# A change to a kernel

A Trainium2 kernel in raw Bass. Each change is traced through the code before it is run; then its result is given, and at the end why.

## The inputs

From the reference program:

~~~python
D_MODEL = 1024
BATCH = 1
SEQ = 256
DEPTH = 2
D_CONV = D_MODEL // 2
D_POOL = D_MODEL // 2
CONV_K = 31
POOL_WINDOWS = (2, 4, 8, 16)
N_POOL_GROUPS = len(POOL_WINDOWS)
POOL_GROUP = D_POOL // N_POOL_GROUPS
POOL_OUT_GROUP = D_MODEL // N_POOL_GROUPS
N_BRANCHES = 2
D_IN = 2 * D_CONV + D_POOL + N_BRANCHES * D_MODEL
N_EXPERT_GROUPS = 4
EXPERTS_PER_GROUP = 8
N_EXPERTS = N_EXPERT_GROUPS * EXPERTS_PER_GROUP
TOP_K = 2
D_EXPERT = D_MODEL // 4
N_MOD = 6
EPS = 1e-6
HEAD_DIM = 64
DIFF_HEADS = 4
DIFF_VDIM = 2 * HEAD_DIM
SB_HEADS = 8
DIFF_WIDTH = DIFF_HEADS * DIFF_VDIM
SB_WIDTH = SB_HEADS * HEAD_DIM
MIX_WIDTH = DIFF_WIDTH + SB_WIDTH
DIFF_QK = DIFF_HEADS * 2 * HEAD_DIM
SB_QK = SB_HEADS * HEAD_DIM
IN_WIDTH = 2 * DIFF_QK + DIFF_WIDTH + 2 * SB_QK + SB_WIDTH
Q_BLOCK = 128
PEER_HEADS = 8
N_KEYS = 128
N_EXPERTS_2 = N_KEYS * N_KEYS
PEER_TOPK = 16
HALF_Q = 128
QUERY_DIM = 2 * HALF_Q
TOKEN_CHUNK = 128
DEEPNORM_ALPHA = (2.0 * DEPTH) ** 0.25
LN_EPS = 1e-5
def setup_inputs(seed=0):
    out = dict(first_inputs(seed))
    for name, value in second_inputs(seed + 1).items():
        if name != "x":
            out[name + "_2"] = value
    return out
def setup_inputs(seed=0):
    import zlib
    import numpy as np
    out = dict(_drawn_inputs(seed))
    spreads = {}
    factors = {'conv_b': 3.312,
     'conv_ln_g': 2.701,
     'conv_ln_b': 4.582,
     'b_conv_out': 3.813,
     'b_router_group': 4.485,
     'b_router_expert': 4.693,
     'subln_g_2': 5.442}
    for name, (base, spread) in spreads.items():
        noise = np.random.default_rng([zlib.crc32(name.encode()), seed]).standard_normal(out[name].shape)
        drawn = base * np.exp(spread * noise) if base else spread * noise
        out[name] = __import__('jax').numpy.asarray(drawn.astype(out[name].dtype))
    for name, factor in factors.items():
        out[name] = (out[name] * factor).astype(out[name].dtype)
    return out
~~~

## The kernel

This version passes the check below. Parts that the changes do not touch are left out, as marked.

~~~python
import math
from contextlib import ExitStack
import concourse.bass as bass
import numpy as np
from concourse import mybir
F32 = mybir.dt.float32
BF16 = mybir.dt.bfloat16
F32R = mybir.dt.float32r
U32 = mybir.dt.uint32
I32 = mybir.dt.int32
ALU = mybir.AluOpType
ACT = mybir.ActivationFunctionType
AX = mybir.AxisListType
P = 128
D = 1024
T = 256
L = 2
KC = D // P
TH = T // P
CK = 31
DCONV = 512
CC = DCONV // P
# ... lines 23 to 25 left out
TOP = 2
EPS1, EPS2 = 1e-6, 1e-5
HD = 64
DH, SH = 4, 8
PH, PTOP, NK = 8, 16, 128
# ... lines 31 to 34 left out
SLOTS = 3
TILE = 2048
# ... lines 37 to 40 left out
J_CONV = J_POOL + POOL_T
J_OUT = J_CONV + CONV_T
# ... lines 43 to 49 stand in the diff
J_U = J_KEY + KEY_T
J_V = J_U + U_T
TILES2 = J_V + U_T
TILES = L * (TILES1 + TILES2)
LIN2_T = IN2_T + WO_T + WQ_T
# ... lines 55 to 61 stand in the diff
MOE_ORDER = []
for _p in range(MOE_PAIRS + 1):
# ... lines 64 to 66 left out
MOE_ROUNDS = len(MOE_ORDER) // MOE_SLOTS
AT_TOKEN, AT_WEIGHT, AT_EXPERT, AT_N = 0, 1, 2, 32
# ... lines 69 to 72 left out
ADA_SLOTS = 4
ADA_STEP = 2
assert ADA_GROUPS * 4 * ADA_N == 6 * D
# ... lines 76 to 81 stand in the diff
UN_WO, UN_WQ, UN_SC, UN_U = 12, 16, 24, 32
UNITS2 = UN_U + U_T
# ... lines 84 to 86 left out
def columns(parts):
    at, out = 0, {}
# ... lines 89 to 92 left out
COL1, NCOL1 = columns([("norm_g", KC), ("b_ada", 6 * KC), ("conv_w", CC * CK), ("conv_b", CC),
                       ("ln_g", CC), ("ln_b", CC), ("b_out", KC), ("pool_scale", KC), ("ffn_g", KC),
                       ("router_w", KC * NR), ("router_b", NR)])
COL2, NCOL2 = columns([("subln_g", 1), ("keep", 1), ("lambda_init", 1), ("ln1_g", KC), ("ln1_b", KC),
                       ("ln2_g", KC), ("ln2_b", KC), ("lam_q", 2 * HD), ("lam_k", 2 * HD)])
COLC, NCOLC = columns([("final_g", KC), ("c", KC)])
def program(nc, w_ada, wstream, w_moe, x_in, params1, params2, consts, inv_count, out):
    ctx = ExitStack()
    with ctx:
        def sb(name, shape, dt=F32):
            return ctx.enter_context(nc.sbuf_tensor(name, shape, dt))
        def sem(name):
            return ctx.enter_context(nc.semaphore(name))
        slot = [sb(f"slot{i}", [P, TILE]) for i in range(SLOTS)]
        w_hi = [sb(f"w_hi{i}", [P, HALF], F32R) for i in range(2)]
        w_lo = [sb(f"w_lo{i}", [P, HALF], F32R) for i in range(2)]
        arena = sb("arena", [P, NK, T])
        xT = sb("xT", [P, KC, T])
        iota = sb("iota", [P, 2 * T])
        ident = sb("ident", [P, P])
# ... lines 113 to 140 stand in the diff
        act_lo = [x_parts[:, 1, b, :] for b in range(2)]
        def par(t, cols, name):
# ... lines 143 to 146 left out
        def flat(at, n):
            return arena[:, at:at + n, :].rearrange("p a b -> p (a b)")
# ... lines 149 to 159 left out
        PPAD = [flat(77 + 5 * i, 5)[:, 0:CC * (T + 16)].rearrange("p (c t) -> p c t", c=CC) for i in range(4)]
        PLD = area(97, 4)
# ... lines 162 to 170 left out
        PICK = flat(16, 8).rearrange("p (q h s) -> p q h s", q=TOP, h=TH)
        XS = flat(24, 18).rearrange("p (k s) -> p k s", k=KC)
# ... lines 173 to 179 stand in the diff
        Y_HI, Y_LO = w_lo[0], w_lo[1]
        DQ, DK, SQT, SKT = area(0, 4), area(4, 4), area(8, 4), area(12, 4)
        DV = flat(16, 4).rearrange("p (h n) -> p h n", h=TH)
        SV = flat(20, 4).rearrange("p (h n) -> p h n", h=TH)
# ... lines 184 to 186 left out
        ATT = [area(40 + i, 1) for i in range(2)]
# ... lines 188 to 198 left out
        LN_STD, LN_SCALE, LN_SHIFT = (flat(8, 1)[:, 40 + 8 * i:42 + 8 * i] for i in range(3))
# ... lines 200 to 219 left out
        acc = ctx.enter_context(nc.psum_tensor("acc", [P, 4, 512], F32))
        duo = ctx.enter_context(nc.psum_tensor("duo", [P, 2, 512], F32))
        lin = [ctx.enter_context(nc.psum_tensor(f"lin{i}", [P, 512], F32))[:, :] for i in range(LB - 1)]
# ... lines 223 to 229 left out
        slot_free = [sem(f"slot_free{i}") for i in range(SLOTS)]
# ... lines 231 to 249 left out
        values_done = sem("values_done")
        lin_free = sem("lin_free")
        stat_in, stat_out = sem("stat_in"), sem("stat_out")
        var_ready, std_ready = sem("var_ready"), sem("std_ready")
        h_ready = sem("h_ready")
# ... lines 255 to 261 stand in the diff
        tok_turned, tok_hi, tok_lo = sem("tok_turned"), sem("tok_hi"), sem("tok_lo")
# ... lines 263 to 269 stand in the diff
        y_lo_ready, spread_done = sem("y_lo_ready"), sem("spread_done")
# ... lines 271 to 275 left out
        sc_done, smax_ready, e_ready = sem("sc_done"), sem("smax_ready"), sem("e_ready")
        att_ready, tr_done, tr_out = sem("att_ready"), sem("tr_done"), sem("tr_out")
# ... lines 278 to 281 left out
        spv_done, spv_hi, mixt_hi = sem("spv_done"), sem("spv_hi"), sem("mixt_hi")
# ... lines 283 to 290 stand in the diff
        final_ready, stored = sem("final_ready"), sem("stored")
# ... lines 292 to 300 left out
        def _(sp):
# ... lines 302 to 308 left out
            def block1_tile(l, j):
                s = j % SLOTS
                turn = l * (TILES1 // SLOTS) + j // SLOTS
                sp.wait_ge(slot_free[s], turn + 1)
                sp.dma_start(slot[s][:, :], wstream[turn * SLOTS + s]).then_inc(w_loaded[s], 16)
            def stream(first, n):
                with sp.Fori(0, n) as i:
                    for s in range(SLOTS):
                        sp.wait_ge(slot_free[s], first + i + 1)
                        sp.dma_start(slot[s][:, :], wstream[(first + i) * SLOTS + s]).then_inc(w_loaded[s], 16)
# ... lines 319 to 328 stand in the diff
                for n in range(first, first + ADA_SLOTS):
                    ada_tile(n)
                for j in range(SLOTS, TILES1):
                    block1_tile(l, j)
                    at = first + ADA_SLOTS + ADA_STEP * (j - SLOTS)
                    for n in range(at, min(at + ADA_STEP, last)):
                        ada_tile(n)
# ... lines 336 to 353 stand in the diff
            pool.dma_start(xT[:, :, :], x_in[:, :, :]).then_inc(x_loaded, 16)
            pool.dma_start(par1[:, 0:NCOL1], params1[0]).then_inc(par1_loaded, 16)
            pool.dma_start(invc[:, :, :], inv_count[:, :, :]).then_inc(inv_loaded, 16)
# ... lines 357 to 408 left out
        def _(pe):
# ... lines 410 to 419 left out
            def linear(count, j, rhs, unit, base_unit):
# ... lines 421 to 428 left out
                last.then_inc(slot_free[j % SLOTS], 1)
            for s in range(SLOTS):
                pe.sem_inc(slot_free[s], 1)
            for s in range(MOE_SLOTS):
                pe.sem_inc(moe_free[s], 1)
            pe.sem_inc(half_done, 2)
# ... lines 435 to 441 stand in the diff
            zero_row = zeros[:, 0:1].to_broadcast([P, 512])
# ... lines 443 to 445 left out
            def close_acc(done):
                for b in range(4):
                    last = mm(acc[:, b, :], zeros[:, :], zero_row, start=False, stop=True)
                last.then_inc(done, 1)
            def half_tile(rings, c, j0, pairs, outs, closed, x_low=None, x_first=False):
                pe.wait_ge(hi_ready, pairs * 2 + c + 1)
                hi, lo = w_hi[c % 2], w_lo[c % 2]
                def add(out_, w, x, start, stop):
                    a, b = (x, w) if x_first else (w, x)
                    return mm(out_, a, b, start=start, stop=stop)
                for out_, terms in outs:
                    for i, (cols_, x) in enumerate(terms):
                        add(out_, hi[:, cols_], x[0], start=(closed and i == 0), stop=False)
                if x_low is not None:
                    pe.wait_ge(*x_low)
                for out_, terms in outs:
                    for cols_, x in terms:
                        last = add(out_, hi[:, cols_], x[1], start=False, stop=False)
                last.then_inc(hi_used, 1)
                if c % 2 == 0:
                    pe.wait_ge(split_ready, pairs + c // 2 + 2)
                else:
                    j = j0 + c // 2
                    pe.wait_ge(slot_free[j % SLOTS], rings + j // SLOTS + 2)
                for out_, terms in outs:
                    for i, (cols_, x) in enumerate(terms):
                        last = add(out_, lo[:, cols_], x[0], start=False, stop=(closed and i == len(terms) - 1))
                last.then_inc(half_done, 1)
            def gather_bank(k):
                return acc[:, k % 7, :] if k % 7 < 4 else lin[k % 7 - 4]
            def whole_x(k):
                return slice(k * P, (k + 1) * P), (x_hi[:, k, :], x_lo[:, k, :])
# ... lines 478 to 650 left out
            with pe.Fori(0, L) as l:
                rings = l * (TILES2 // SLOTS) + L * (TILES1 // SLOTS)
                units = l * UNITS2 + BASE2
                stat0 = l * 4 + (L * 4 + 1)
                pairs = l * PAIRS2
                def split_linear(t):
# ... lines 657 to 684 stand in the diff
                    return slice((hh % 2) * HD, (hh % 2 + 1) * HD)
                def sb_scores(hh):
                    if hh >= 2:
                        pe.wait_ge(zs_ready, l * SH + hh - 1)
                    bank, r, c = sb_bank[hh % 2], sb_rows(hh), hh // 2
                    mm(bank[:, 0:T], SKT[r, c, 0:P], SQT[r, c, :], start=True, stop=True)
                    mm(bank[:, T:SW], SKT[r, c, P:T], SQT[r, c, P:T], start=True, stop=True).then_inc(z_done, 1)
                def sb_sums(hh):
# ... lines 693 to 698 left out
                    mm(bank[:, T:SW], later[:, :], LS[:, hh, T:SW], start=True, stop=True).then_inc(sums_done, 1)
                def sb_values(w4):
                    for q in range(2):
                        pe.wait_ge(ww_ready, l * (SH // 2) + (2 * w4 + q + 1))
                        for hh in (4 * w4 + 2 * q, 4 * w4 + 2 * q + 1):
                            o, c = sb_bank[w4][sb_rows(hh), :], hh // 2 % 2
                            mm(o[:, c * T:(c + 1) * T], SV[:, 0, hh * HD:(hh + 1) * HD], WW[:, hh, 0:T],
                               start=True, stop=False)
# ... lines 707 to 713 stand in the diff
                for d in range(8):
                    b, h = divmod(d, DH)
# ... lines 716 to 721 stand in the diff
                    for kb in range(b + 1):
                        last = nc.tensor.transpose(lin[d % 2][:, kb * P:(kb + 1) * P],
# ... lines 724 to 729 stand in the diff
                    last = mm(o[:, P:T], DV[:, 1, h * P:(h + 1) * P], ATT_T[:, h, 1, P:T], start=False, stop=True)
# ... lines 731 to 776 left out
                pe.wait_ge(lin_free, units + UN_SC + LB)
                w = loaded(rings, J_KEY)[:, :].rearrange("p (s n) -> p s n", s=HP)
                for s in range(8):
                    th, q = divmod(s, 4)
                    pe.wait_ge(lin_free, units + UN_SC + s + 1)
                    for a in range(4):
                        hp = 4 * q + a
                        last = mm(lin[(UN_SC + s) % LB][:, a * P:(a + 1) * P], QT[:, hp, th * P:(th + 1) * P],
# ... lines 785 to 798 stand in the diff
                        a = q * TH + th
# ... lines 800 to 821 stand in the diff
                    for a in range(2):
                        outs = token_outs(lambda th: (act_hi[a][:, th * P:(th + 1) * P],
# ... lines 824 to 833 left out
        def _(act):
            A = nc.scalar.activation
            def gather_bank(k):
# ... lines 837 to 843 stand in the diff
                act.wait_ge(hi_used, number + c + 1)
                if c % 2 == 0:
                    act.wait_ge(split_ready, pairs + c // 2 + 1)
                else:
                    act.wait_ge(slot_free[(j - 1) % SLOTS], rings + (j - 1) // SLOTS + 2)
# ... lines 849 to 854 stand in the diff
                act.wait_ge(half_done, number + 2)
            def unit1(l, u):
# ... lines 857 to 867 left out
                return lin[u % LB]
            def unit2(l, u):
# ... lines 870 to 877 stand in the diff
                    tile_through(count, J_KEY)
                return lin[u % LB]
            def root(value, src, dst):
                act.wait_ge(var_ready, value)
                A(dst, src, ACT.Sqrt).then_inc(std_ready, 1)
            act.sem_inc(lin_free, LB)
# ... lines 884 to 972 left out
            with act.Fori(0, L) as l:
                units = l * UNITS2 + BASE2
                rings = l * (TILES2 // SLOTS) + L * (TILES1 // SLOTS)
# ... lines 976 to 991 stand in the diff
                    root(L * 3 + 1 + l * 2 + n + 1, LN_STD, LN_STD)
                    act.wait_ge(ln_scaled, l * 2 + n + 1)
                    A(ZN[:, 1, :], acc[:, 2:4, :].rearrange("p b n -> p (b n)"), ACT.Identity,
                      scale=LN_SCALE[:, 1:2], bias=LN_SHIFT[:, 1:2]).then_inc(far_ready, 1)
                    g, b = par(par2, COL2, name_g), par(par2, COL2, name_b)
                    for k in range(KC):
                        act.wait_ge(ln_turned, l * 8 + n * 4 + k // 2 + 1)
                        last = A(xT[:, k, :], turned_bank(k // 2)[:, k % 2 * T:(k % 2 + 1) * T], ACT.Identity,
                                 scale=g[:, k:k + 1], bias=b[:, k:k + 1])
# ... lines 1001 to 1012 left out
                def move(d):
                    b, h = divmod(d, DH)
                    act.wait_ge(tr_done, l * 8 + d + 1)
                    A(ATT_T[:, h, 0:b + 1, b * P:(b + 1) * P],
                      lin[d % 2][:, 0:(b + 1) * P].rearrange("p (k q) -> p k q", k=b + 1),
                      ACT.Copy).then_inc(tr_out, 1)
                def sb_decay(hh):
                    act.wait_ge(zs_ready, l * SH + hh + 1)
                    A(LS[:, hh], ZS[:, hh], ACT.Abs)
# ... lines 1022 to 1026 left out
                def sb_weights(q):
                    pair = slice(2 * q, 2 * q + 2)
                    act.wait_ge(wl_ready, l * SH + (2 * q + 2))
                    A(WW[:, pair], WW[:, pair], ACT.Exp).then_inc(ww_ready, 1)
                for d in range(8):
                    soft(d)
# ... lines 1033 to 1040 stand in the diff
                for q in range(2):
                    last = A(DSQ[:, 2 * q:2 * q + 2], lin[q][:, :].rearrange("p (c t) -> p c t", c=2), ACT.Square)
# ... lines 1043 to 1046 left out
                A(DRS, accT[:, 0:4, :], ACT.Ln, scale=1.0 / (2 * HD), bias=EPS_COL).then_inc(dln_ready, 1)
                act.drain()
                A(DRS, DRS, ACT.Exp, scale=-0.5).then_inc(drs_ready, 1)
                for q in range(4):
                    sb_weights(q)
                for w4 in range(2):
# ... lines 1053 to 1061 stand in the diff
                        high_part(rings, 2 * (J_WQ + j) + 2, 0, pairs)
                        high_part(rings, 2 * (J_WQ + j) + 3, 0, pairs)
                    else:
                        high_part(rings, 0, J_U, pairs + LIN2_T)
                    A(QT[:, 2 * j:2 * j + 2], unit2(l, UN_WQ + j)[:, :].rearrange("p (c t) -> p c t", c=2),
                      ACT.Copy).then_inc(lin_free, 1)
# ... lines 1068 to 1073 left out
                def gelu(j, i):
                    halves_done(pairs * 2 + i * 6 + (2 * j + 2))
                    A(arena[:, bass.ds(i * 6 + 2 * j, 2), :],
                      lin[(UN_U + j) % LB][:, :].rearrange("p (c t) -> p c t", c=2), ACT.Gelu).then_inc(lin_free, 1)
                def u_steps(i):
                    for s in range(SLOTS):
                        high_part(rings + i, 2 * s + 1, J_U, pairs + i * 3)
                        high_part(rings + i, 2 * s + 2, J_U, pairs + i * 3)
                        gelu(s, i)
# ... lines 1083 to 1088 left out
                A(BE, BE, ACT.Exp).then_inc(be_ready, 1)
                gelu_table()
# ... lines 1091 to 1119 stand in the diff
            act.wait_ge(final_ready, 1)
# ... lines 1121 to 1123 left out
        def _(dve):
            V = nc.vector
            TT, TS, STT = V.tensor_tensor, V.tensor_scalar, V.scalar_tensor_tensor
# ... lines 1127 to 1148 left out
            def low_part(c, j, number, arena_col=None):
                dve.wait_ge(hi_ready, number + c + 1)
                if arena_col is not None:
                    TT(act_lo[c % 2].unsqueeze(1), arena[:, bass.ds(arena_col, 1), :], act_hi[c % 2].bitcast(F32).unsqueeze(1),
                       ALU.subtract).then_inc(act_lo_ready, 1)
                dve.wait_ge(half_done, number + c + 1)
                TT(w_lo[c % 2][:, :], slot[j % SLOTS][:, (c % 2) * HALF:(c % 2 + 1) * HALF], w_hi[c % 2][:, :].bitcast(F32),
                   ALU.subtract).then_inc(slot_free[j % SLOTS] if c % 2 else split_ready, 1)
# ... lines 1157 to 1472 left out
            def ln_split(done):
                for j in range(4):
                    dve.wait_ge(x_chunks, done + j + 1)
                    last = split_x(xT, slice(2 * j, 2 * j + 2))
                return last
            with dve.Fori(0, L) as l:
                units = l * UNITS2 + BASE2
                stat0 = l * 4 + (L * 4 + 1)
                root0 = l * 2 + (L * 3 + 1)
# ... lines 1482 to 1488 stand in the diff
                TT(LAM_PRODUCTS, lq, par(par2, COL2, "lam_k"), ALU.mult)
# ... lines 1490 to 1499 left out
                def shifted(d):
                    b, h = divmod(d, DH)
# ... lines 1502 to 1508 stand in the diff
                    V.tensor_reduce(rsm[:, a:a + 2], s[:, :, 0:kv], AX.X, ALU.max)
                    dve.drain()
                    TS(rsm[:, a:a + 2], rsm[:, a:a + 2], -1.0, None, ALU.mult).then_inc(smax_ready, 1)
                def combined(d):
                    b, h = divmod(d, DH)
                    kv = (b + 1) * P
# ... lines 1515 to 1528 left out
                def sb_softplus(q):
                    pair = slice(2 * q, 2 * q + 2)
                    dve.wait_ge(l1_ready, l * (SH // 2) + (q + 1))
                    STT(LS[:, pair], ZS[:, pair], 0.0, LS[:, pair], ALU.max, ALU.add).then_inc(sp_ready, 1)
# ... lines 1533 to 1536 left out
                for d in range(8):
                    shifted(d)
# ... lines 1539 to 1544 stand in the diff
                sb_softplus(1)
# ... lines 1546 to 1558 left out
                TT(x_lo[:, 0:4, :], MIXT[:, 0:4], x_hi[:, 0:4, :].bitcast(F32), ALU.subtract).then_inc(mixt_split, 1)
                for w4 in range(2):
                    dve.wait_ge(spv_hi, l * 2 + w4 + 1)
                    c = slice(4 + 2 * w4, 6 + 2 * w4)
# ... lines 1563 to 1569 stand in the diff
                for c in range(2 * J_WQ + 2, 2 * LIN2_T):
                    low_part(c, c // 2, number)
                number = l * (2 * PAIRS2) + 2 * LIN2_T
# ... lines 1573 to 1649 left out
                for th in range(TH):
                    TT(picks[:, 2, th, :].rearrange("p (h j) -> p h j", h=PH), BE[:, th],
# ... lines 1652 to 1685 stand in the diff
                for c in range(U_T // SLOTS * 6, 2 * U_T):
# ... lines 1687 to 1691 left out
def kernel(**inputs):
# ... lines 1693 to 1705 left out
    at = 0
    def put(t):
        nonlocal at
        stream[at:at + t.shape[0], :, 0:t.shape[2]] = t
        at += t.shape[0]
    def halved(t):
        return t.reshape(-1, P, KC, 2, P).transpose(0, 1, 3, 2, 4).reshape(-1, P, TILE)
    for l in range(L):
        put(k_tiles(f["w_in"][l], [0, 2, 1, 3] + list(range(4, 14))))
        put(f["pool_w"][l].transpose(1, 0, 2).reshape(1, P, -1))
        put(f["w_conv_out"][l].reshape(CC, P, 2, 512).transpose(2, 1, 0, 3).reshape(2, P, -1))
# ... lines 1717 to 1723 stand in the diff
        u = f["expert_u_2"][l].reshape(P, U_T, 2, KC, P)
# ... lines 1725 to 1728 left out
    par1 = np.stack([np.concatenate([
# ... lines 1730 to 1764 left out
~~~

## The check

Each version is built for the chip and then run in the instruction-level simulator with its race detector on. The run must end, and the outputs must be finite and agree with the reference within bounds. A version can fail by a data race, a semaphore race, a deadlock, NaN or inf, wrong values, a read of memory that it has not written, or a refusal by the build. The simulator fills memory that was never written with NaN and refuses most reads of bytes that still belong to an earlier tile.

## Change 1, to the kernel above

~~~diff
--- before.py
+++ after.py
@@ -43,7 +43,8 @@
 TILES1 = J_OUT + OUT_T
 MEAN_AT, VAR_AT = 10, 12
 IN2_T, WO_T, WQ_T, KEY_T, U_T = 12, 4, 8, 1, NK // 2
-VALUE_TILES = (4, 5, 10, 11)
+QK_T = 8
+VALUE_TILES = range(QK_T, IN2_T)
 J_WO = IN2_T
 J_WQ = J_WO + WO_T
 J_KEY = J_WQ + WQ_T
@@ -55,7 +56,9 @@
 PAIRS2 = LIN2_T + 2 * U_T
 CAP = 64
 WINDOWS = 2 * T + CAP
-MOE_SLOTS = 9
+MOE_SLOTS = 13
+MOE_HOME, MOE_RING, MOE_X = 9, 2, 2
+assert MOE_HOME + MOE_RING + MOE_X == MOE_SLOTS
 OVER = 7
 STEPS = NE + OVER
 MOE_PAIRS = (STEPS + 1) // 2
@@ -76,6 +79,17 @@
 assert TILES1 % SLOTS == 0 and TILES2 % SLOTS == 0
 HEAD = 13
 G4 = T // 4
+HOTS = 2
+C_TAIL = 2 * SLOTS * HEAD
+C_GATES = C_TAIL + 3
+GROUPS_AT = {}
+for _g in range(G4):
+    GROUPS_AT.setdefault(C_GATES + _g // 4 * 3 + (0, 1, 2, 2)[_g % 4], []).append(_g)
+assert max(GROUPS_AT) == 2 * U_T
+def tokens_gated(tile):
+    return 4 * sum(len(gs) for c, gs in GROUPS_AT.items() if c <= 2 * tile + 2)
+def columns_filled(c):
+    return (c - 3) // 2 * 2 + 2
 LB = 3
 UN_POOL, UN_CONV, UN_OUT, UN_ROUT = 14, 18, 22, 26
 UNITS1 = 27
@@ -113,28 +127,28 @@
         ones = sb("ones", [P, P])
         later = sb("later", [P, P])
         zeros = sb("zeros", [P, P], BF16)
-        par1 = sb("par", [P, max(NCOL1, NCOL2)])
+        par1 = sb("par", [P, max(NCOL1, NCOL2 + T)])
         par2 = par1
         cst = sb("cst", [P, NCOLC])
         c_act = sb("c_act", [P, KC])
-        c_wide = sb("c_wide", [P, KC, 32])
         mods = sb("mods", [P, L * 6 * KC])
         mod = sb("mod", [P, 6 * KC])
         gain = sb("gain", [P, 2 * KC])
-        picksT = sb("picksT", [P, 3, T])
-        invc = sb("invc", [P, CC, T])
-        attr = sb("attr", [P, TH, TOP, AT_N])
+        slotsT = iota[:, P:3 * P].bitcast(BF16).rearrange("p (q t) -> p q t", q=2)
+        gatesT = par1[:, NCOL2:NCOL2 + T]
         expect = sb("expect", [P, MOE_PAIRS])
         table = sb("table", [P, STEPS + 1 + OVER + 1], I32)
         slot_w = sb("slot_w", [P, 2])
         lamb = sb("lamb", [P, 16])
         rsm = sb("rsm", [P, 16])
         REGION = nc.sbuf_usable_end // 32 * 32 - 4 * 2 * KC * T
-        assert nc.sbuf_base <= REGION
         x_parts = nc.alloc_sbuf_tensor_at("x_parts", [P, 2, KC, T], F32R, offset=REGION)
-        HOTS = 3
-        hot = nc.alloc_sbuf_tensor_at("hot", [P, HOTS, 2, 4, P], F32, offset=REGION)
-        gated_hot = nc.alloc_sbuf_tensor_at("gated_hot", [P, 2, 4, P], F32, offset=REGION + 4 * HOTS * 8 * P)
+        SHARED = REGION - 4 * HOTS * 8 * P
+        assert nc.sbuf_base <= SHARED
+        hot = nc.alloc_sbuf_tensor_at("hot", [P, HOTS, 2, 4, P], F32, offset=SHARED)
+        invc = nc.alloc_sbuf_tensor_at("invc", [P, CC, T], F32, offset=SHARED)
+        c_wide = nc.alloc_sbuf_tensor_at("c_wide", [P, KC, 32], F32, offset=SHARED + 4 * CC * T)
+        attr = nc.alloc_sbuf_tensor_at("attr", [P, TH, TOP, AT_N], F32, offset=SHARED + 4 * (CC * T + KC * 32))
         ada_home = nc.alloc_sbuf_tensor_at("ada_home", [P, 2, TILE], F32, offset=REGION)
         x_hi, x_lo = x_parts[:, 0], x_parts[:, 1]
         act_hi = [x_parts[:, 0, b, :] for b in range(2)]
@@ -173,7 +187,8 @@
         XW = [flat(42 + 4 * b, 4).rearrange("p (k s) -> p k s", k=KC) for b in range(2)]
         XA = flat(50, 3)[0:AT_N, 0:WINDOWS]
         RT2 = flat(53, 3)
-        moe_slot = [flat(56 + 8 * i, 8) for i in range(MOE_SLOTS)]
+        moe_slot = [flat(56 + 8 * i, 8) for i in range(MOE_HOME)] + [slot[i][:, :] for i in range(MOE_RING)]
+        moe_slot += [ada_home[:, i, :] for i in range(MOE_X)]
         XTOK = [x_parts[:, q].rearrange("p k t -> p (k t)") for q in range(2)]
         PICKS = w_hi[0][:, :].rearrange("p (h s) -> p h s", h=TH)
         SPREAD = [w_hi[1][:, b * T:(b + 1) * T] for b in range(2)]
@@ -255,7 +270,7 @@
         pooled_ready, mixed_ready = sem("pooled_ready"), sem("mixed_ready")
         cvn_ready, cvs_ready = sem("cvn_ready"), sem("cvs_ready")
         h2_ready = sem("h2_ready")
-        h2_split, mixt_split, x3_split = sem("h2_split"), sem("mixt_split"), sem("x3_split")
+        mixt_split, x3_split = sem("mixt_split"), sem("x3_split")
         rl_ready, re_ready = sem("rl_ready"), sem("re_ready")
         moe_loaded = [sem(f"moe_loaded{i}") for i in range(MOE_SLOTS)]
         moe_free = [sem(f"moe_free{i}") for i in range(MOE_SLOTS)]
@@ -263,7 +278,7 @@
         onehot_ready, counted = sem("onehot_ready"), sem("counted")
         picks_ready, attr_done, attr_out = sem("picks_ready"), sem("attr_done"), sem("attr_out")
         gathered, gather_out = sem("gathered"), sem("gather_out")
-        table_made, over_ready, ring_open = sem("table_made"), sem("over_ready"), sem("ring_open")
+        table_made, over_ready = sem("table_made"), sem("over_ready")
         window_ready, gu_done, silu_done = sem("window_ready"), sem("gu_done"), sem("silu_done")
         act_ready, turned, act_t_ready = sem("act_ready"), sem("turned"), sem("act_t_ready")
         spread_ready, y_done, y_hi_ready = sem("spread_ready"), sem("y_done"), sem("y_hi_ready")
@@ -283,8 +298,9 @@
         bl_ready, be_ready = sem("bl_ready"), sem("be_ready")
         routed = sem("routed")
         ptr_done, ptr_out = sem("ptr_done"), sem("ptr_out")
-        hot_ready, scaled_hot = sem("hot_ready"), sem("scaled_hot")
+        hot_ready, scaled_hot, applied = sem("hot_ready"), sem("scaled_hot"), sem("applied")
         g_done, gated = sem("g_done"), sem("gated")
+        gelu_ready = sem("gelu_ready")
         acc_done, ln_scaled = sem("acc_done"), sem("ln_scaled")
         near_ready, far_ready = sem("near_ready"), sem("far_ready")
         ln_turned, x_chunks = sem("ln_turned"), sem("x_chunks")
@@ -319,10 +335,16 @@
             def expert_tile(l, i, at):
                 s = i % MOE_SLOTS
                 sp.wait_ge(moe_free[s], l * MOE_ROUNDS + i // MOE_SLOTS + 1)
+                if i < MOE_SLOTS and s >= MOE_HOME + MOE_RING:
+                    sp.wait_ge(gather_out, l * KC + KC)
+                elif i < MOE_SLOTS and s >= MOE_HOME:
+                    sp.wait_ge(slot_free[s - MOE_HOME], (l + 1) * (TILES1 // SLOTS) + 1)
                 sp.dma_start(moe_slot[s], w_moe[at]).then_inc(moe_loaded[s], 16)
             for l in range(L):
                 first, last = ada_range(l)
                 for j in range(SLOTS):
+                    if l >= 1 and j < MOE_RING:
+                        sp.wait_ge(moe_free[MOE_HOME + j], l * MOE_ROUNDS + 1)
                     block1_tile(l, j)
                 if l >= 1:
                     sp.wait_ge(moe_out, l)
@@ -336,18 +358,18 @@
                 for s in range(ADA_SLOTS):
                     sp.wait_ge(ada_free[s], last // ADA_SLOTS + 1)
                 sp.wait_ge(mixed_ready, l + 1)
-                sp.sem_inc(ring_open, 1)
                 first_over = MOE_AT[NE, 0]
                 for i, (step, q) in enumerate(MOE_ORDER):
                     if i == first_over:
                         sp.wait_ge(over_ready, l + 1)
-                        sp.sem_inc(ring_open, 1)
                     if step < NE:
                         expert_tile(l, i, l * (3 * NE) + (3 * step + q))
                     else:
                         j = STEPS + 1 + step - NE
                         e = sp.value_load(table[0:1, j:j + 1], min_val=0, max_val=NE - 1)
                         expert_tile(l, i, (l * NE + e) * 3 + q)
+            for s in range(MOE_RING):
+                sp.wait_ge(moe_free[MOE_HOME + s], L * MOE_ROUNDS + 1)
             stream(L * (TILES1 // SLOTS), L * (TILES2 // SLOTS))
         @block.gpsimd
         def _(pool):
@@ -435,7 +457,6 @@
             pe.sem_inc(hi_used, 2)
             for s in range(ADA_SLOTS):
                 pe.sem_inc(ada_free[s], 1)
-            pe.sem_inc(g_done, 2)
             pe.wait_ge(consts_made, 1)
             pe.wait_ge(zeros_made, 1)
             pe.wait_ge(wide_ready, 1)
@@ -657,28 +678,31 @@
                     for n in range(2):
                         half_tile(rings, 2 * t + n, 0, pairs,
                                   [(lin[t % LB][:, n * T:(n + 1) * T], [whole_x(k) for k in range(KC)])], True)
-                def split_values(t):
-                    bank = lin[t % LB]
-                    mm(bank[:, :], zeros[:, :], zero_row, start=True, stop=False)
-                    for a in range(2):
-                        outs = [(bank[:, th * T:(th + 1) * T],
-                                 [(slice(k * T, (k + 1) * T),
-                                   [x_parts[:, q, 4 * a + k, th * P:(th + 1) * P] for q in range(2)])
-                                  for k in range(KC // 2)]) for th in range(TH)]
-                        half_tile(rings, 2 * t + a, 0, pairs, outs, False, x_first=True)
-                    mm(bank[:, :], zeros[:, :], zero_row, start=False, stop=True).then_inc(values_done, 1)
+                def value_half(v, a):
+                    bank = acc[:, 2 + v % 2, :]
+                    if a == 0:
+                        if v >= 2:
+                            pe.wait_ge(lin_free, units + (QK_T + v - 1 + LB))
+                        mm(bank, zeros[:, :], zero_row, start=True, stop=False)
+                    outs = [(bank[:, th * T:(th + 1) * T],
+                             [(slice(k * T, (k + 1) * T),
+                               [x_parts[:, q, 4 * a + k, th * P:(th + 1) * P] for q in range(2)])
+                              for k in range(KC // 2)]) for th in range(TH)]
+                    half_tile(rings, 2 * (QK_T + v) + a, 0, pairs, outs, False, x_first=True)
+                    if a == 1:
+                        mm(bank, zeros[:, :], zero_row, start=False, stop=True).then_inc(values_done, 1)
                 pe.wait_ge(alpha_made, 1)
                 pe.wait_ge(x2_ready, l + 1)
-                for j in range(IN2_T):
+                for j in range(QK_T):
                     pe.wait_ge(lin_free, units + j + 1)
-                    (split_values if j in VALUE_TILES else split_linear)(j)
+                    split_linear(j)
                 def scores(d):
                     b, h = divmod(d, DH)
                     if d >= 2:
                         pe.wait_ge(smax_ready, l * 8 + d - 1)
                     for m in range(2):
                         r = slice(m * HD, (m + 1) * HD)
-                        last = mm(acc[:, 2 * (d % 2) + m, 0:(b + 1) * P], DQ[r, h, b * P:(b + 1) * P],
+                        last = mm(acc[:, m, d % 2 * T:d % 2 * T + (b + 1) * P], DQ[r, h, b * P:(b + 1) * P],
                                   DK[r, h, 0:(b + 1) * P], start=True, stop=True)
                     last.then_inc(sc_done, 1)
                 def sb_rows(hh):
@@ -707,7 +731,7 @@
                             last = mm(o[:, c * T + P:(c + 1) * T], SV[:, 1, hh * HD:(hh + 1) * HD],
                                       WW[:, hh, T:SW], start=False, stop=True)
                     last.then_inc(spv_done, 1)
-                pe.wait_ge(lin_free, units + IN2_T + LB)
+                pe.wait_ge(lin_free, units + QK_T + LB)
                 for d in range(2):
                     scores(d)
                     sb_scores(d)
@@ -716,6 +740,7 @@
                     if d + 2 < 8:
                         scores(d + 2)
                         sb_scores(d + 2)
+                    value_half(d // 2, d % 2)
                     pe.wait_ge(att_ready, l * 8 + d + 1)
                     if d >= 2:
                         pe.wait_ge(tr_out, l * 8 + d - 1)
@@ -724,6 +749,7 @@
                                                    ATT[d % 2][:, 0, kb * P:(kb + 1) * P], ident[:, :])
                     last.then_inc(tr_done, 1)
                 pe.wait_ge(tr_out, l * 8 + 8)
+                pe.wait_ge(lin_free, units + IN2_T + LB)
                 for h in range(DH):
                     o = lin[h // 2][:, h % 2 * T:(h % 2 + 1) * T]
                     mm(o, DV[:, 0, h * P:(h + 1) * P], ATT_T[:, h, 0, :], start=True, stop=False)
@@ -785,14 +811,14 @@
                                   w[:, hp, :], start=True, stop=True)
                     last.then_inc(slot_free[J_KEY % SLOTS] if s == 7 else part_done, 1)
                 pairs_u = pairs + LIN2_T
-                def u_tile(j, i):
-                    pe.wait_ge(lin_free, units + i * SLOTS + (UN_U + j + 1))
-                    for a in range(2):
-                        half_tile(rings + i, 2 * j + a, J_U, pairs_u + i * SLOTS,
-                                  [(lin[(UN_U + j) % LB][:, a * T:(a + 1) * T], [whole_x(k) for k in range(KC)])], True)
+                def u_half(c, i):
+                    out_ = lin[(UN_U + c // 2) % LB][:, c % 2 * T:(c % 2 + 1) * T]
+                    half_tile(rings + i, c, J_U, pairs_u + i * SLOTS, [(out_, [whole_x(k) for k in range(KC)])], True)
                 with pe.Fori(0, HEAD) as i:
                     for s in range(SLOTS):
-                        u_tile(s, i)
+                        pe.wait_ge(lin_free, units + i * SLOTS + (UN_U + s + 1))
+                        u_half(2 * s, i)
+                        u_half(2 * s + 1, i)
                 pe.wait_ge(routed, l + 1)
                 for q in range(3):
                     for th in range(TH):
@@ -800,22 +826,20 @@
                         last = nc.tensor.transpose(acc[:, 2 + a // 4, (a % 4) * P:(a % 4 + 1) * P],
                                                    picks[:, q, th, :], ident[:, :])
                 last.then_inc(ptr_done, 1)
-                with pe.Fori(HEAD, U_T // SLOTS) as i:
-                    for s in range(SLOTS):
-                        u_tile(s, i)
-                u_tile(U_T - 1, 0)
-                def gate_group(g, i):
-                    n = l * G4 + i * 6 + g
-                    pe.wait_ge(scaled_hot, n + 1)
+                def gate_group(g):
+                    pe.wait_ge(scaled_hot, l * G4 + (g + 1))
+                    if g >= 4:
+                        pe.wait_ge(applied, l * G4 + (g - 3))
                     for t in range(4):
-                        last = mm(acc[:, g % HOTS, t * P:(t + 1) * P], gated_hot[:, g % 2, t, :],
+                        last = mm(acc[:, g % 4, t * P:(t + 1) * P], hot[:, g % HOTS, 0, t, :],
                                   hot[:, g % HOTS, 1, t, :], start=True, stop=True)
                     last.then_inc(g_done, 1)
-                with pe.Fori(0, G4 // 6) as i:
-                    for g in range(6):
-                        gate_group(g, i)
-                for g in range(G4 // 6 * 6, G4):
-                    gate_group(g, 0)
+                for c in range(C_TAIL, 2 * U_T):
+                    if c % 2 == 0:
+                        pe.wait_ge(lin_free, units + (UN_U + c // 2 + 1))
+                    u_half(c % 6, c // 6)
+                    for g in GROUPS_AT.get(c + 1, []):
+                        gate_group(g)
                 pe.wait_ge(gated, l + 1)
                 residual()
                 def v_tile(j, i):
@@ -837,7 +861,7 @@
                 return acc[:, k % 7, :] if k % 7 < 4 else lin[k % 7 - 4]
             def tile_through(rings, j):
                 act.wait_ge(slot_free[j % SLOTS], rings + j // SLOTS + 2)
-            def high_part(rings, c, j0, pairs, arena_col=None):
+            def high_part(rings, c, j0, pairs, arena_col=None, final=None):
                 j = j0 + c // 2
                 number = pairs * 2
                 act.wait_ge(w_loaded[j % SLOTS], (rings + j // SLOTS + 1) * 16)
@@ -849,6 +873,8 @@
                 last = A(w_hi[c % 2][:, :], slot[j % SLOTS][:, (c % 2) * HALF:(c % 2 + 1) * HALF], ACT.Copy)
                 if arena_col is not None:
                     act.wait_ge(half_done, number + c + 1)
+                    if final is not None:
+                        act.wait_ge(gated, final)
                     last = A(act_hi[c % 2].unsqueeze(1), arena[:, bass.ds(arena_col, 1), :], ACT.Copy)
                 last.then_inc(hi_ready, 1)
             def halves_done(number):
@@ -870,8 +896,6 @@
                 count = l * (TILES2 // SLOTS) + L * (TILES1 // SLOTS)
                 if UN_SC <= u < UN_SC + 7:
                     act.wait_ge(part_done, l * PARTS2 + (L * PARTS1 + u - UN_SC + 1))
-                elif u in VALUE_TILES:
-                    act.wait_ge(values_done, l * len(VALUE_TILES) + VALUE_TILES.index(u) + 1)
                 elif u < UN_SC:
                     halves_done(l * (2 * PAIRS2) + (2 * u + 2))
                 else:
@@ -976,16 +1000,17 @@
                 pairs = l * PAIRS2
                 high_part(rings, 0, 0, pairs)
                 high_part(rings, 1, 0, pairs)
-                for j in range(IN2_T):
+                for j in range(QK_T):
                     high_part(rings, 2 * j + 2, 0, pairs)
                     high_part(rings, 2 * j + 3, 0, pairs)
-                    bank = unit2(l, j)[:, :].rearrange("p (c t) -> p c t", c=2)
                     which, half = divmod(j, 2)
-                    if which in (2, 5):
-                        dst = (DV if which == 2 else SV)[:, :, half * T:(half + 1) * T]
-                    else:
-                        dst = {0: DQ, 1: DK, 3: SQT, 4: SKT}[which][:, 2 * half:2 * half + 2]
-                    A(dst, bank, ACT.Copy).then_inc(lin_free, 1)
+                    A((DQ, DK, SQT, SKT)[which][:, 2 * half:2 * half + 2],
+                      unit2(l, j)[:, :].rearrange("p (c t) -> p c t", c=2), ACT.Copy).then_inc(lin_free, 1)
+                def values_out(v):
+                    act.wait_ge(values_done, l * len(VALUE_TILES) + (v + 1))
+                    which, half = divmod(v, 2)
+                    A((DV, SV)[which][:, :, half * T:(half + 1) * T],
+                      acc[:, 2 + v % 2, :].rearrange("p (c t) -> p c t", c=2), ACT.Copy).then_inc(lin_free, 1)
                 act.wait_ge(lam_in, l + 1)
                 A(lamb[:, 2:4], lamb[:, 0:2], ACT.Exp).then_inc(lam_exp, 1)
                 def ln_normalized(n, name_g, name_b):
@@ -1033,8 +1058,12 @@
                     sb_decay(d)
                     if d >= 1:
                         move(d - 1)
+                        high_part(rings, 2 * QK_T + d + 1, 0, pairs)
+                    if d >= 2 and d % 2 == 0:
+                        values_out(d // 2 - 1)
                 act.drain()
                 sb_log(0)
+                values_out(3)
                 move(7)
                 sb_log(1)
                 act.wait_ge(dpv_done, l + 1)
@@ -1053,9 +1082,8 @@
                     act.wait_ge(spv_done, l * 2 + w4 + 1)
                     A(x_hi[:, 4 + 2 * w4:6 + 2 * w4], sb_bank[w4][:, :].rearrange("p (c t) -> p c t", c=2),
                       ACT.Copy).then_inc(spv_hi, 1)
-                for j in range(WO_T):
-                    high_part(rings, 2 * (J_WO + j) + 2, 0, pairs)
-                    high_part(rings, 2 * (J_WO + j) + 3, 0, pairs)
+                for c in range(2 * J_WO + 1, 2 * J_WQ + 2):
+                    high_part(rings, c, 0, pairs)
                 ln_normalized(0, "ln1_g", "ln1_b")
                 for j in range(WQ_T):
                     if j < WQ_T - 1:
@@ -1091,29 +1119,34 @@
                 with act.Fori(HEAD - 1, HEAD) as i:
                     u_steps(i)
                 act.wait_ge(ptr_done, l + 1)
-                A(picksT[:, 0:2, :], acc[:, 2, :].rearrange("p (q t) -> p q t", q=2), ACT.Copy)
-                A(picksT[:, 2, :], acc[:, 3, 0:T], ACT.Copy).then_inc(ptr_out, 1)
-                with act.Fori(HEAD, U_T // SLOTS) as i:
-                    u_steps(i)
-                high_part(rings, 2 * U_T - 1, J_U, pairs)
-                gelu(U_T - 1, 0)
-                def scale_group(g, i):
-                    n = l * G4 + i * 6 + g
-                    act.wait_ge(hot_ready, n + 1)
-                    act.wait_ge(g_done, n + 1)
+                A(slotsT, acc[:, 2, :].rearrange("p (q t) -> p q t", q=2), ACT.Copy)
+                A(gatesT, acc[:, 3, 0:T], ACT.Copy).then_inc(ptr_out, 1)
+                def gelu_parts(t):
+                    done = tokens_gated(t)
+                    bank = lin[(UN_U + t) % LB][:, :].rearrange("p (c t) -> p c t", c=2)
+                    halves_done(pairs * 2 + 2 * t + 2)
+                    if done > 0:
+                        last = A(bank[:, :, 0:done], bank[:, :, 0:done], ACT.Gelu)
+                    if done < T:
+                        last = A(arena[:, 2 * t:2 * t + 2, done:T], bank[:, :, done:T], ACT.Gelu)
+                    last.then_inc(gelu_ready, 1)
+                def scale_group(g):
+                    act.wait_ge(hot_ready, l * G4 + (g + 1))
                     for t in range(4):
-                        last = A(gated_hot[:, g % 2, t, :], hot[:, g % HOTS, 0, t, :], ACT.Identity,
-                                 scale=picksT[:, 2, bass.ds(i * 24 + (4 * g + t), 1)])
+                        last = A(hot[:, g % HOTS, 0, t, :], hot[:, g % HOTS, 0, t, :], ACT.Identity,
+                                 scale=gatesT[:, 4 * g + t:4 * g + t + 1])
                     last.then_inc(scaled_hot, 1)
-                with act.Fori(0, G4 // 6) as i:
-                    for g in range(6):
-                        scale_group(g, i)
-                for g in range(G4 // 6 * 6, G4):
-                    scale_group(g, 0)
-                act.wait_ge(gated, l + 1)
+                for c in range(C_TAIL, 2 * U_T):
+                    if c + 1 < 2 * U_T:
+                        high_part(rings, c + 1, J_U, pairs)
+                    if c % 2 == 0 and c > C_TAIL:
+                        gelu_parts(c // 2 - 1)
+                    for g in GROUPS_AT.get(c + 1, []):
+                        scale_group(g)
+                gelu_parts(U_T - 1)
                 with act.Fori(0, U_T // SLOTS) as i:
                     for c in range(2 * SLOTS):
-                        high_part(rings + i, c, J_V, pairs + i * 3 + U_T, i * 6 + c)
+                        high_part(rings + i, c, J_V, pairs + i * 3 + U_T, i * 6 + c, l + 1 if c == 0 else None)
                 for c in range(U_T // SLOTS * 6, 2 * U_T):
                     high_part(rings, c, J_V, pairs + U_T, c)
                 ln_normalized(1, "ln2_g", "ln2_b")
@@ -1482,7 +1515,7 @@
                 def moved2(u):
                     dve.wait_ge(lin_free, units + u + 1 + LB)
                 number = l * (2 * PAIRS2)
-                for c in range(2 * IN2_T + 2):
+                for c in range(2 * QK_T + 1):
                     low_part(c, c // 2, number)
                 dve.wait_ge(par2_loaded, l * 16 + 16)
                 lq = par(par2, COL2, "lam_q")
@@ -1502,7 +1535,7 @@
                     kv = (b + 1) * P
                     s = SCO[d % 2]
                     dve.wait_ge(sc_done, l * 8 + d + 1)
-                    STT(s[:, :, 0:kv], acc[:, 2 * (d % 2):2 * (d % 2) + 2, 0:kv], HD ** -0.5,
+                    STT(s[:, :, 0:kv], acc[:, 0:2, d % 2 * T:d % 2 * T + kv], HD ** -0.5,
                         ALIBI[:, h, b, 0:kv].unsqueeze(1).to_broadcast([P, 2, kv]), ALU.mult, ALU.add)
                     dve.drain()
                     a = 4 * (d % 2)
@@ -1539,6 +1572,7 @@
                     sb_scaled(d)
                     if d >= 1:
                         combined(d - 1)
+                    low_part(2 * QK_T + 1 + d, QK_T + (d + 1) // 2, number)
                 combined(7)
                 dve.drain()
                 sb_softplus(0)
@@ -1563,7 +1597,7 @@
                     last = TT(x_lo[:, c, :], sb_bank[w4][:, :].rearrange("p (c t) -> p c t", c=2),
                               x_hi[:, c, :].bitcast(F32), ALU.subtract)
                 last.then_inc(mixt_split, 1)
-                for c in range(2 * J_WO + 2, 2 * J_WQ + 2):
+                for c in range(2 * J_WO + 1, 2 * J_WQ + 2):
                     low_part(c, c // 2, number)
                 ln_statistics(l * 2 + 1, root0 + 1)
                 ln_split(l * 8).then_inc(x3_split, 1)
@@ -1652,34 +1686,43 @@
                        BS[:, th].unsqueeze(2).to_broadcast([P, PH, PTOP]), ALU.mult)
                 dve.drain().then_inc(routed, 1)
                 low_part(HEAD_C, J_U + HEAD_C // 2, number)
-                with dve.Fori(HEAD, U_T // SLOTS) as i:
-                    for c in range(2 * SLOTS):
-                        low_part(c, J_U + c // 2, number + i * 6)
-                for c in range(U_T // SLOTS * 6, 2 * U_T):
-                    low_part(c, J_U + c // 2, number)
-                def hot_rows(g, i):
-                    at = bass.ds(i * 24 + 4 * g, 4)
+                def hot_rows(g):
                     TT(hot[:, g % HOTS], iota[:, 0:P].unsqueeze(1).unsqueeze(1).to_broadcast([P, 2, 4, P]),
-                       picksT[:, 0:2, at].unsqueeze(3).to_broadcast([P, 2, 4, P]), ALU.is_equal)\
+                       slotsT[:, :, 4 * g:4 * g + 4].unsqueeze(3).to_broadcast([P, 2, 4, P]), ALU.is_equal)\
                         .then_inc(hot_ready, 1)
-                def apply_gates(g, i):
-                    dve.wait_ge(g_done, l * G4 + i * 6 + g + 3)
-                    a = arena[:, :, bass.ds(i * 24 + 4 * g, 4)]
-                    TT(a, a, acc[:, g % HOTS, :].rearrange("p (t n) -> p n t", t=4), ALU.mult)
-                dve.wait_ge(ptr_out, l + 1)
-                dve.wait_ge(lin_free, units + UNITS2 + LB)
-                V.memset(lamb[:, 8:9], 0.0)
-                for g in range(HOTS):
-                    hot_rows(g, 0)
-                with dve.Fori(0, G4 // 6) as i:
-                    for g in range(6):
-                        apply_gates(g, i)
-                        hot_rows(g + HOTS, i)
-                for g in range(G4 // 6 * 6, G4):
-                    apply_gates(g, 0)
-                    if g + HOTS < G4:
-                        hot_rows(g + HOTS, 0)
-                dve.drain().then_inc(gated, 1)
+                def apply_gates(g, filled):
+                    dve.wait_ge(g_done, l * G4 + (g + 1))
+                    a = arena[:, :, 4 * g:4 * g + 4]
+                    gate = acc[:, g % 4, :].rearrange("p (t n) -> p n t", t=4)
+                    last = TT(a[:, 0:filled], a[:, 0:filled], gate[:, 0:filled], ALU.mult)
+                    if filled < NK:
+                        last = V.tensor_copy(a[:, filled:NK], gate[:, filled:NK])
+                    last.then_inc(applied, 1)
+                def gated_columns(t):
+                    dve.drain()
+                    dve.wait_ge(gelu_ready, l * (U_T - C_TAIL // 2) + (t - C_TAIL // 2 + 1))
+                    done = tokens_gated(t)
+                    if done > 0:
+                        a = arena[:, 2 * t:2 * t + 2, 0:done]
+                        bank = lin[(UN_U + t) % LB][:, :].rearrange("p (c t) -> p c t", c=2)
+                        TT(a, a, bank[:, :, 0:done], ALU.mult).then_inc(lin_free, 1)
+                    else:
+                        dve.sem_inc(lin_free, 1)
+                for c in range(C_TAIL, 2 * U_T + 2):
+                    if c < 2 * U_T:
+                        low_part(c, J_U + c // 2, number)
+                    if c == C_TAIL:
+                        dve.wait_ge(ptr_out, l + 1)
+                        for g in range(HOTS):
+                            hot_rows(g)
+                    if c % 2 == 1 and c >= C_TAIL + 3:
+                        gated_columns((c - 3) // 2)
+                    for g in GROUPS_AT.get(c, []):
+                        apply_gates(g, columns_filled(c))
+                        if g + HOTS < G4:
+                            hot_rows(g + HOTS)
+                    if c == 2 * U_T:
+                        dve.drain().then_inc(gated, 1)
                 with dve.Fori(0, U_T // SLOTS) as i:
                     for c in range(2 * SLOTS):
                         low_part(c, J_V + c // 2, number + i * 6 + 2 * U_T, i * 6 + c)
@@ -1717,7 +1760,7 @@
         put(k_tiles(f["w_out"][l]))
     for l in range(L):
         t = k_tiles(f["w_in_2"][l])
-        put(np.stack([t[j] if j in VALUE_TILES else halved(t[j])[0] for j in range(IN2_T)]))
+        put(np.stack([halved(t[j])[0] for j in (0, 1, 2, 3, 6, 7, 8, 9)] + [t[j] for j in (4, 5, 10, 11)]))
         put(f["w_o_2"][l].reshape(WO_T, 2, P, D).transpose(0, 2, 1, 3).reshape(WO_T, P, -1))
         put(halved(k_tiles(f["w_query_2"][l])))
         put(f["sub_keys_2"][l].transpose(3, 0, 1, 2).reshape(1, P, -1))
~~~

### Trace

1. Hunks, in order.
- Constants: `QK_T = 8`, `MOE_SLOTS = 13` (9 home, 2 ring, 2 in `ada_home`), `HOTS = 2`, `C_TAIL = 78`, `C_GATES = 81`, `GROUPS_AT`.
- Buffers: `par` widens by T for `gatesT`; `slotsT` is a bf16 view of `iota[:, 128:384]`; `hot`, `invc`, `c_wide`, `attr` share `SHARED`; `moe_slot` gains `slot[0..1]` and two `ada_home` halves.
- Semaphores: `h2_split`, `ring_open` go; `applied`, `gelu_ready` arrive.
- SP: new waits on `gather_out`, `slot_free`, `moe_free`.
- PE: no seed for `g_done`; `value_half` uses `acc` banks 2 and 3 inside the d loop; `scores` moves to banks 0 and 1 at column `d % 2 * T`; gate groups on `acc[:, g % 4]` interleave with `u_half`.
- ACT: `final`, `values_out`, moved `high_part` calls, `gelu_parts`, in-place `scale_group`.
- DVE: `shifted` follows the new layout; `low_part` moves into the d loop; `apply_gates`, `gated_columns`.
- Host: tile order.

2. Asserts. For g = 63: 81 + 15·3 + 2 = 128 = 2·64, so the `GROUPS_AT` assert holds, and 9 + 2 + 2 = 13. The `expert_tile` round count needs `len(MOE_ORDER)` divisible by 13. STEPS = 32 + 7 = 39, and three tiles per step (`3 * step + q`) give 117 = 9·13. Lines 64 to 66, which build the order, are left out. The SBUF total cannot be formed because constants in the tensor sizes (`HALF`, `NR`) are left out. Removed per partition: `c_wide` 1024, `picksT` 3072, `invc` 4096, `attr` 512, total 8704 bytes. Added: `SHARED` 4·2·8·128 = 8192, plus at most 1024 in `par`. Net growth is at most 512 bytes.

3. Scores before the change. `scores(d)` wrote banks 2·(d%2) and 2·(d%2)+1, and `shifted(d)` read the same pair. Even d used banks 0 and 1, odd d banks 2 and 3. The wait `pe.wait_ge(smax_ready, l * 8 + d - 1)` kept each bank pair to one engine at a time.

4. Scores after the change. The write is `acc[:, m, d % 2 * T:d % 2 * T + (b + 1) * P]` for m = 0, 1. `acc` is `[P, 4, 512]` fp32, so each index of dim 1 is one 2 KiB bank.
- d = 0: columns 0:128 of banks 0 and 1.
- d = 1: columns 256:384 of the same banks.
- d = 4: columns 0:256.
- d = 7: columns 256:512.
All are in bounds, and `shifted` reads `acc[:, 0:2, d % 2 * T:d % 2 * T + kv]`, the matching columns. Each matmul has `start=True, stop=True`. That clears written-bits over the bank but not data, so the other half's scores stay readable.

5. Does anything keep PE out of banks 0 and 1 while DVE reads them? Take l = 0. PE passes `lin_free >= units + QK_T + LB` and issues `scores(0)`, whose last matmul raises `sc_done` to 1. Then come `sb_scores(0)` and `scores(1)`. Both waits sit under `if d >= 2` and `if hh >= 2`, so for d = 0 and 1 PE waits on nothing. DVE in `shifted(0)` waits `sc_done >= 1` and runs the `STT` reading banks 0 and 1, columns 0:128, all 128 partitions. `scores(1)` writes 128 partitions of banks 0 and 1, columns 256:384. PE does not wait for the `STT` (that would be `smax_ready >= 1`), and the `STT` does not wait for `sc_done >= 2`. The two are unordered.

6. Do disjoint columns excuse it? The Trainium skill, PSUM — Partial Sum Buffer, states that two engines on one bank and 32-partition quadrant at once raise `PSUM_COLLISION`, whether they touch the same bytes or disjoint columns, and that PSUM is guarded by bank and quadrant, not by address. Here a TensorE write and a VectorE read cover all four quadrants of banks 0 and 1. The finding is a bank conflict that nothing orders.

7. Later trips. PE trip 0 issues `scores(2)` after `smax_ready >= 1`, that is after `shifted(0)`. `shifted(1)` needs only `sc_done >= 2` and follows on DVE, reading columns 256:384 while `scores(2)` writes 0:128 of the same banks. A middle trip: `scores(5)` waits `smax_ready >= 4`, unordered with `shifted(4)`. The last: `scores(7)` waits `smax_ready >= 6`, unordered with `shifted(6)`. Every pair (`scores(d + 1)`, `shifted(d)`) conflicts, in both layers.

8. Value halves. Bank is 2 + v % 2. `lin_free` starts at LB; eight QK copies bring it to units + 11, and `values_out(0)` to units + 12. v = 2 waits units + 8 + 1 + 3 = units + 12, so bank 2 is read out before reuse; v = 3 waits + 13. The final wait units + 12 + 3 = 15 covers `values_out(3)`. PE half 16 + d needs `hi_ready >= pairs*2 + 17 + d`. ACT gives c = 0..17 before the loop and c = 17 + d at trip d ≥ 1, after `move(d - 1)`, which needs only `tr_done` of PE trip d − 1. The last is c = 24, continued by `range(2 * J_WO + 1, ...)` = 25. DVE does c = 0..16, then 17 + d up to 24 with j = 8 + (d+1)//2 = c // 2, then 25. `low_part(17 + d)` needs `half_done >= number + 18 + d`, which with the seed 2 is half 15 + d, done in PE trip d − 1. No cycle appears. The host order (0,1,2,3,6,7,8,9, then 4,5,10,11) matches DQ, DK, SQT, SKT, DV, SV.

9. Gate tail. `gate_group(g)` waits `applied >= l*G4 + g - 3`, freeing bank g % 4 from `apply_gates(g - 4)`. `hot_rows(g + 2)` follows `apply_gates(g)`, whose `g_done >= g + 1` shows PE is finished with that `hot` slot. At c = 81, `columns_filled` = 80, tiles up to 39, and `gated_columns(39)` has just waited `gelu_ready`. `tokens_gated(39)` counts c ≤ 80, giving 0; `tokens_gated(40)` counts c = 81, 82, giving 8, both applied before `gated_columns(40)` at c = 83. At c = 128, filled = 126 and the copy writes columns 126:128; `tokens_gated(63)` = 256. `gated` rises at c = 128, before `gated_columns(63)` at c = 129, which writes arena columns 126:128. ACT reads those only in the last V halves, after `half_done` counts that depend on later DVE `low_part` calls, so the order holds through them.

10. Aliases. `slotsT` overwrites `iota[:, 128:384]` after `ptr_done`; `hot_rows` reads only `iota[:, 0:P]`. Other readers of `iota`, `invc`, `attr` and `c_wide`, the reload of `par`, and the PE and gather side of `moe_free` and `gather_out` are left out. No use of `h2_split` or `ring_open` remains in the printed lines. On SP, `slot_free >= (l + 1) * (TILES1 // SLOTS) + 1` frees the ring slot before the first expert tile, and `moe_free >= L * MOE_ROUNDS + 1` precedes `stream`.

11. Weighing. The printed first-block changes and the asserts close. Steps 5 to 7 give an unordered TensorE write against a VectorE read of PSUM banks 0 and 1, first `scores(1)` against `shifted(0)` in layer 0 of the second loop. The lack of order holds on every schedule and comes before the gate tail. The values themselves would be addressed correctly, so a pass would need the shared bank to go unreported. The forecast is a data race by PSUM bank conflict.

Verdict before the run: it fails with a data race (chance of passing: 17 in 100).

### Result

The version failed with a data race.

~~~text
PsumBankConflict: PSUM bank conflict (core 0): DVE READ(acc) and the earlier PE WRITE(acc) both use PSUM bank 0, partitions 0-31, and nothing orders them: the earlier instruction is PE instruction #3220 and engine DVE is only synchronized with PE instructions through #3217.
Prior Instruction I-5676 :  PE Matmult out=[dt.float32@acc_set+256:[[2048, 128], [1, 128]]] in=[dt.float32@arena_set+1280:[[32768, 64], [1, 128]], dt.float32@arena_set+256:[[32768, 64], [1, 128]]] start_tensor_calc=True stop_tensor_calc=True tile_size=(64, 128) tile_position=(0, 0) 
Current Instruction I-15495 : DVE TensorScalarPtr wait:S[sc_done]>=R[DVE_tmp_15492] out=[dt.float32@arena_set+8192:[[32768, 128], [256, 2], [1, 128]]] in=[dt.float32@acc_set:[[2048, 128], [512, 2], [1, 128]], 0.125, dt.float32@arena_set+6144:[[32768, 128], [0, 2], [1, 128]]] op0=AluOpType.mult reverse0=False op1=AluOpType.add reverse1=False apply_transpose=False is_tensor_scalar_addr=False is_scalar_tensor_tensor=True is_tensor_tensor_scan=False negate_second_output=False 
~~~

## Trying a fix

Steps 5 to 7 found this. The message's PE write at `acc_set+256` over 128 columns is `scores(1)`; the `DVE READ(acc)` at offset 0 with stride 512 is `shifted(0)`. Each `scores(d)` must wait for `shifted(d - 1)`, while `m` keeps separate banks for its two row tiles.

~~~diff
--- before.py
+++ after.py
@@ -699,6 +699,6 @@
                 def scores(d):
                     b, h = divmod(d, DH)
-                    if d >= 2:
-                        pe.wait_ge(smax_ready, l * 8 + d - 1)
+                    if d >= 1:
+                        pe.wait_ge(smax_ready, l * 8 + d)
                     for m in range(2):
                         r = slice(m * HD, (m + 1) * HD)
~~~

`scores(d)` now follows the read in `shifted(d - 1)`, and `sc_done` already orders the other direction. At PE trip d the new wait needs `shifted(d + 1)`; the DVE work before it needs halves and transposes only through PE trip d - 1, so no cycle appears. No space is added. Left-out lines, the gate tail and the aliases may still hide a fault, which keeps the chance moderate. Chance of passing: 68 in 100.

The patched version passed the check.

The pass confirms that the wait of `scores(d)` on `shifted(d - 1)` removes the conflict; the patched version was not run on a chip. The cause's "Each `scores(d)`" holds for d = 1 to 7: `scores(0)` gets no such wait. The patch cures the fault and keeps the change's layout. It gives up the overlap of `scores(d + 1)` with the `STT`, `tensor_reduce` and `TS` of `shifted(d)`.

## Why change 1 failed

The rule comes from the Trainium skill, PSUM — Partial Sum Buffer: two engines on one bank and quadrant at the same time collide even at disjoint columns. The wait lines were the same before the change, where `2 * (d % 2) + m` kept neighbouring d in different banks. By that page a chip would raise `PSUM_COLLISION` and could read wrong scores when the accesses overlap (not run).

The trace in hindsight. Step 5 decided it, with step 6 supplying the rule, and both hold. The first result settles the doubt of step 2, since the version built, and that of step 11, since the shared bank was reported. It stops before the gate tail. The patched version leaves that code as the change wrote it and passed the check, which bears out step 9 in the simulator, though no run tested those hunks alone. Step 1 is wrong that `par` widens by T: its width becomes `max(NCOL1, NCOL2 + T)`, and `NCOL1` is 216 + 9 * `NR`, already above `NCOL2` = 291 if `NR` counts at least the 32 experts. The bound of at most 1024 bytes in step 2 still holds. Step 2 inferred 117 tiles from `3 * step + q`, since the lines that build `MOE_ORDER` are left out. Step 5 rested on the body of `mm` being free of further waits, and step 10 left open the readers of the aliased buffers that are not printed.

To carry over. When a change turns a PSUM double buffer from alternate banks into column halves of one bank, check that the writer of trip d + 1 is ordered against the reader of trip d. A wait that reaches back two trips is not enough once neighbouring trips use the same bank and quadrants.
